# A change to a kernel

A Trainium2 kernel in Tile for eight cores. Each change is traced through the code before it is run; then its result is given, and at the end why.

## The reference

~~~python
import math
import jax, jax.numpy as jnp
from jax import lax
import numpy as np
D_MODEL = 1024
BATCH = 1
SEQ = 2048
DEPTH = 1
N_HEADS = 16
HEAD_DIM = D_MODEL // N_HEADS
N_MIXERS = 2
CHUNK = 64
LEFT_CHUNKS = 8
BAND = (LEFT_CHUNKS + 1) * CHUNK
REL_CLIP = 128
N_REL = (CHUNK - 1) + REL_CLIP + 1
Q_BLOCK = 128
D_FF = int(math.ceil(D_MODEL * 8 / 3 / 256) * 256)
N_A_LAYERS = (DEPTH + N_MIXERS - 1) // N_MIXERS
RMS_EPS = 1e-6
kernel_name = "hybrid_chunkattn_stickbreak_trunk"
def rms_norm(x, g):
    xf = x.astype(jnp.float32)
    y = xf * lax.rsqrt(jnp.mean(xf * xf, axis=-1, keepdims=True) + RMS_EPS)
    return (y * g.astype(jnp.float32)).astype(x.dtype)
def split_heads(h, w_qkv):
    b, s, _ = h.shape
    qkv = (h @ w_qkv).reshape(b, s, 3, N_HEADS, HEAD_DIM)
    qkv = jnp.transpose(qkv, (2, 0, 3, 1, 4))
    return qkv[0], qkv[1], qkv[2]
def merge_heads(o):
    b, h, s, d = o.shape
    return jnp.transpose(o, (0, 2, 1, 3)).reshape(b, s, h * d)
def chunk_relpos_attention(h, w_qkv, w_o, rel_bias):
    b, s, _ = h.shape
    n_chunks = s // CHUNK
    q, k, v = split_heads(h, w_qkv)
    i_idx = np.arange(CHUNK)[:, None]
    j_idx = np.arange(BAND)[None, :]
    rel = np.clip(LEFT_CHUNKS * CHUNK + i_idx - j_idx, -(CHUNK - 1), REL_CLIP) + (CHUNK - 1)
    bias = jnp.take(rel_bias, jnp.asarray(rel, dtype=jnp.int32), axis=1).astype(jnp.float32)
    scale = 1.0 / math.sqrt(HEAD_DIM)
    outs = []
    for c in range(n_chunks):
        k0 = max(0, (c - LEFT_CHUNKS) * CHUNK)
        k1 = (c + 1) * CHUNK
        n_keys = k1 - k0
        q_blk = q[:, :, c * CHUNK:(c + 1) * CHUNK]
        sc = jnp.einsum('bhqd,bhkd->bhqk', q_blk, k[:, :, k0:k1]).astype(jnp.float32) * scale
        sc = sc + bias[None, :, :, BAND - n_keys:]
        p = jax.nn.softmax(sc, axis=-1).astype(v.dtype)
        outs.append(jnp.einsum('bhqk,bhkd->bhqd', p, v[:, :, k0:k1]))
    o = jnp.concatenate(outs, axis=2)
    return merge_heads(o) @ w_o
def stick_breaking_attention(h, w_qkv, w_o):
    b, s, _ = h.shape
    q, k, v = split_heads(h, w_qkv)
    scale = 1.0 / math.sqrt(HEAD_DIM)
    outs = []
    for qb in range(s // Q_BLOCK):
        n_keys = (qb + 1) * Q_BLOCK
        q_blk = q[:, :, qb * Q_BLOCK:(qb + 1) * Q_BLOCK]
        z = jnp.einsum('bhqd,bhkd->bhqk', q_blk, k[:, :, :n_keys]).astype(jnp.float32) * scale
        t_pos = qb * Q_BLOCK + np.arange(Q_BLOCK)
        causal = jnp.asarray((np.arange(n_keys)[None, :] < t_pos[:, None])[None, None])
        log_keep = jnp.where(causal, jax.nn.log_sigmoid(-z), 0.0)
        suffix = lax.cumsum(log_keep, axis=3, reverse=True) - log_keep
        a = jnp.where(causal, jnp.exp(jax.nn.log_sigmoid(z) + suffix), 0.0).astype(v.dtype)
        outs.append(jnp.einsum('bhqk,bhkd->bhqd', a, v[:, :, :n_keys]))
    o = jnp.concatenate(outs, axis=2)
    return merge_heads(o) @ w_o
def swiglu(h, w_gate, w_up, w_down):
    return (jax.nn.silu(h @ w_gate) * (h @ w_up)) @ w_down
def setup_float32(seed: int = 0) -> dict:
    key = jax.random.key(0)
    ks = jax.random.split(key, 12)
    d, f = D_MODEL, D_FF
    nrm = lambda k, shape, fan: jax.random.normal(k, shape, jnp.float32) * (fan ** -0.5)
    gain = lambda k: 1.0 + 0.02 * jax.random.normal(k, (DEPTH, d), jnp.float32)
    return {
        "x": jax.random.normal(ks[0], (BATCH, SEQ, d), jnp.float32),
        "g_pre_mix": gain(ks[1]),
        "g_post_mix": gain(ks[2]),
        "w_qkv": nrm(ks[3], (DEPTH, d, 3 * d), d),
        "w_o": nrm(ks[4], (DEPTH, d, d), d),
        "rel_bias": 0.5 * jax.random.normal(ks[5], (N_A_LAYERS, N_HEADS, N_REL), jnp.float32),
        "g_pre_ffn": gain(ks[6]),
        "g_post_ffn": gain(ks[7]),
        "w_gate": nrm(ks[8], (DEPTH, d, f), d),
        "w_up": nrm(ks[9], (DEPTH, d, f), d),
        "w_down": nrm(ks[10], (DEPTH, f, d), f),
    }
def reference_float32(x, g_pre_mix, g_post_mix, w_qkv, w_o, rel_bias, g_pre_ffn, g_post_ffn, w_gate, w_up, w_down):
    for i in range(DEPTH):
        h = rms_norm(x, g_pre_mix[i])
        if i % N_MIXERS == 0:
            m = chunk_relpos_attention(h, w_qkv[i], w_o[i], rel_bias[i // N_MIXERS])
        else:
            m = stick_breaking_attention(h, w_qkv[i], w_o[i])
        x = x + rms_norm(m, g_post_mix[i])
        h = rms_norm(x, g_pre_ffn[i])
        x = x + rms_norm(swiglu(h, w_gate[i], w_up[i], w_down[i]), g_post_ffn[i])
    return x
_drawn_inputs = setup_float32
def setup_float32(seed=0):
    import zlib
    import numpy as np
    out = dict(_drawn_inputs(seed))
    spreads = {}
    factors = {'g_post_mix': 3.414, 'g_pre_ffn': 3.305, 'g_post_ffn': 4.957}
    for name, (base, spread) in spreads.items():
        noise = np.random.default_rng([zlib.crc32(name.encode()), seed]).standard_normal(out[name].shape)
        drawn = base * np.exp(spread * noise) if base else spread * noise
        out[name] = __import__('jax').numpy.asarray(drawn.astype(out[name].dtype))
    for name, factor in factors.items():
        out[name] = (out[name] * factor).astype(out[name].dtype)
    return out
def setup_inputs():
    return {k: jnp.asarray(v).astype(jnp.bfloat16) for k, v in setup_float32(0).items()}
def reference(**inputs):
    out = reference_float32(**{k: v.astype(jnp.float32) for k, v in inputs.items()})
    return jax.tree.map(lambda v: v.astype(jnp.bfloat16), out)
~~~

## The kernel

This version passes the check below. Lines that stand in the diff are not repeated here, as marked.

~~~python
import numpy as np
import concourse.bass as bass
import concourse.tile as tile
from concourse import mybir
from concourse.libnrt import (
    PhysicalAddress,
    get_dma_mask_from_physical,
    logical_to_physical_core_id,
)
BF = mybir.dt.bfloat16
F32 = mybir.dt.float32
ACT = mybir.ActivationFunctionType
ALU = mybir.AluOpType
EPS = 1e-6
H = 16
FF = 2816
NF = 22
def input_shard_spec():
    return {"x": (None, ("core_a", "core_b", "hbm"), None)}
def _peer(arm, r):
    lg = arm.logical - arm.logical % 8 + r
    me = logical_to_physical_core_id(arm.logical, arm.node_id_4, trn_type="TRN2")
    phys = logical_to_physical_core_id(lg, arm.node_id_4, trn_type="TRN2")
    pa = PhysicalAddress.from_phys(phys)
    return dict(
        pid=pa.pnc,
        routing_id=pa.rid,
        dma_engine_mask=get_dma_mask_from_physical(me, phys),
    )
def _inc(arm, src):
    lg = arm.logical - arm.logical % 8 + src
    me = logical_to_physical_core_id(arm.logical, arm.node_id_4, trn_type="TRN2")
    phys = logical_to_physical_core_id(lg, arm.node_id_4, trn_type="TRN2")
    return bin(get_dma_mask_from_physical(phys, me)).count("1")
def kernel(tc, ins, outs):
    nc = tc.nc
    out = outs[0]
    x_d, wqkv_d, wo_d = ins["x"], ins["w_qkv"], ins["w_o"]
    GROUPS = [list(range(8))]
    POOL, SP = mybir.EngineType.Pool, mybir.EngineType.SP
    from contextlib import ExitStack
    es = ExitStack()
    with es:
        sb = es.enter_context(tc.sbuf_pool(name="sb", bufs=1))
        dr = es.enter_context(
            tc.tile_pool(name="dr", bufs=1, space=bass.MemoryType.DRAM)
        )
        ps = es.enter_context(tc.psum_pool(name="ps", bufs=1))
        def T(name, shape, dtype, offset):
            return sb.tile(shape, dtype, name=name, offset=offset)
        WK, WV, WQ, WO, GA, UP, REST = 0, 16384, 32768, 49152, 65536, 110592, 155648
        cur = [REST]
        def R(name, shape, dtype):
            n = int(np.prod(shape[1:])) * (4 if dtype == F32 else 2)
            o = cur[0]
            cur[0] += (n + 31) // 32 * 32
            t = T(name, shape, dtype, o)
            return t
        wk = T("wk", [128, 8, 1024], BF, WK)
        wv = T("wv", [128, 8, 1024], BF, WV)
        wq = T("wq", [128, 8, 1024], BF, WQ)
        wo = T("wo", [128, 8, 1024], BF, WO)
        x_sb = R("x_sb", [128, 2, 1024], BF)
        act0_off = cur[0]
        cur[0] += 5632
        hT = T("hT", [128, 8, 256], BF, act0_off)
        x2 = [x_sb[:, i, :] for i in range(2)]
        gpm = R("gpm", [128, 1024], BF)
        qbd_off = cur[0]
        qbd = R("qbd", [128, 2, 8, 2, 128], BF)
        kt_own = R("kt_own", [128, 8, 256], BF)
# ... lines 72 to 77 stand in the diff
        gT = R("gT", [128, 16], F32)
        stat = R("stat", [128, 64], F32)
# ... lines 80 to 163 stand in the diff
                    nc.tensor.matmul(
# ... lines 165 to 188 stand in the diff
            else:
# ... lines 190 to 196 stand in the diff
                        rhs=wv[:, k, n * 512 : (n + 1) * 512], start=(k == 0), stop=(k == 7),
                    )
                dst = v_own[:, t, n * 8 : (n + 1) * 8, 0:64]
                src = va[:].rearrange("p (h d) -> p h d", d=64)
                if n:
# ... lines 202 to 217 stand in the diff
            for arm in tc.SwitchCoreId([POOL], n=256):
                rank = arm.logical % 8
                if rank == 7:
                    cc.wait_entry_barrier(synchronizes=[kt_halo[:], v_halo[:]])
                for i, (own, halo) in enumerate(((kt_own, kt_halo), (v_own, v_halo))):
# ... lines 223 to 235 stand in the diff
            return kt_own[:, m, (i - 4) * 128 : (i - 3) * 128]
        def v_tile(i, h):
# ... lines 238 to 352 stand in the diff
            with tc.collective(
                replica_groups=GROUPS, shared_outs=[recv[rt][:]], sems=1, alternate_barrier_sems=True
            ) as cc:
                for arm in tc.SwitchCoreId([POOL, SP], n=256):
                    rank = arm.logical % 8
                    if rank:
                        cc.remote_dma(
                            recv[rt][:, rank - 1, :], oo[rt][:], remote_sem=cc.sems[0], **_peer(arm, 0)
                        )
                    else:
                        nc.sync.dma_start(out=out_v[:, 0, rt, :], in_=oo[rt][:])
                        inc = sum(_inc(arm, s) for s in range(1, 8))
# ... lines 365 to 395 stand in the diff
~~~

## The check

Each version is built for the chip and then run in the instruction-level simulator with its race detector on. The run must end, and the outputs must be finite and agree with the reference within bounds. A version can fail by a data race, a semaphore race, a deadlock, NaN or inf, wrong values, a read of memory that it has not written, or a refusal by the build. The simulator fills memory that was never written with NaN and refuses most reads of bytes that still belong to an earlier tile. Tile gives a tile its slot at its first write; tiles of one tag take their slots in the order in which the code first writes them, while other ready work may be reordered; a deadlock over slots is found when the kernel is built. The race detector takes semaphore waits and drains, with what follows from them, as order. Queue order serves between TensorE's matmuls and transposes, except in the row-tile case below; on another engine it does not order a compute instruction's write after an earlier compute instruction's read, whatever the distance. It also counts as data races, when nothing orders them, two engines on one PSUM bank and 32-partition quadrant, reads included; two matmuls from different row tiles of one tiling mode into one bank and quadrant; and two Pool instructions in which different Q7 cores both read or both write the same 16 partitions, the cores being counted from each operand's start partition. A wait on an engine's compute instruction covers its earlier compute instructions. Most reads of SBUF or PSUM bytes last written under another tensor's name are refused, padding included.

## Change 1, to the kernel above

~~~diff
--- before.py
+++ after.py
@@ -72,6 +72,7 @@
         kt_halo = R("kt_halo", [128, 2, 8, 256], BF)
         v_own = R("v_own", [128, 2, H, 65], BF)
         v_halo = R("v_halo", [128, 2, 2, H, 65], BF)
+        eb_off = cur[0]
         eb = R("eb", [128, H, 2, 128], BF)
         ident = R("ident", [128, 128], BF)
         anti = R("anti", [128, 128], BF)
@@ -80,84 +81,80 @@
         eps_t = R("eps_t", [128, 1], F32)
         mhalf = R("mhalf", [128, 1], F32)
         assert cur[0] <= 212800, cur[0]
+        def after(inst, *others):
+            for o in others:
+                tc.add_manual_dep(
+                    inst.ins, o.ins.name,
+                    mybir.DependencyInfo(mybir.DependencyClass.Sync, mybir.DependencyReason.DATA),
+                    reason="bound the loads in flight",
+                )
+        stream = []
+        def load(dst, src, ahead=3):
+            d = nc.sync.dma_start(out=dst, in_=src)
+            if len(stream) >= ahead:
+                after(d, stream[-ahead])
+            stream.append(d)
+        rb = T("rb", [H, 192], BF, GA)
+        ext = T("ext", [H, 384], BF, GA + 512)
+        nb = T("nb", [H, 1], F32, GA + 2048)
+        graw = T("graw", [16, 128], BF, GA + 4096)
         x_v = x_d[0].rearrange("(t p) c -> p t c", p=128)
+        wqkv_v = wqkv_d[0].rearrange("(k p) c -> p k c", p=128)
         nc.sync.dma_start(out=x_sb[:, 0, :], in_=x_v[:, 0, :])
         nc.scalar.dma_start(out=x_sb[:, 1, :], in_=x_v[:, 1, :])
-        wqkv_v = wqkv_d[0].rearrange("(k p) c -> p k c", p=128)
-        for w, c0 in ((wk, 1024), (wv, 2048), (wq, 0)):
-            for k0 in (0, 4):
-                nc.sync.dma_start(
-                    out=w[:, k0 : k0 + 4, :],
-                    in_=wqkv_v[:, k0 : k0 + 4, c0 : c0 + 1024],
-                )
-        wo_v = wo_d[0].rearrange("(k p) c -> p k c", p=128)
-        nc.sync.dma_start(out=wo[:], in_=wo_v)
+        for k0 in (0, 4):
+            nc.sync.dma_start(out=wk[:, k0 : k0 + 4, :], in_=wqkv_v[:, k0 : k0 + 4, 1024:2048])
+        nc.gpsimd.dma_start(out=rb[:], in_=ins["rel_bias"][0])
+        nc.gpsimd.dma_start(
+            out=graw[0:8, :], in_=ins["g_pre_mix"][0].rearrange("(a b) -> a b", b=128)
+        )
+        nc.gpsimd.dma_start(
+            out=graw[8:16, :], in_=ins["g_pre_ffn"][0].rearrange("(a b) -> a b", b=128)
+        )
+        nc.vector.memset(mhalf[:], -0.5)
+        nc.gpsimd.memset(anti[:], 0.0)
+        nc.gpsimd.affine_select(
+            out=anti[:], in_=anti[:], compare_op=ALU.not_equal, fill=1.0, base=-127,
+            pattern=[[1, 128]], channel_multiplier=1,
+        )
         nc.gpsimd.memset(ident[:], 0.0)
         nc.gpsimd.affine_select(
             out=ident[:], in_=ident[:], compare_op=ALU.not_equal, fill=1.0, base=0,
             pattern=[[-1, 128]], channel_multiplier=1,
         )
-        nc.gpsimd.memset(anti[:], 0.0)
-        nc.gpsimd.affine_select(
-            out=anti[:], in_=anti[:], compare_op=ALU.not_equal, fill=1.0, base=-127,
-            pattern=[[1, 128]], channel_multiplier=1,
-        )
-        nc.vector.memset(eps_t[:], EPS)
-        nc.vector.memset(mhalf[:], -0.5)
-        rb = T("rb", [H, 192], BF, GA)
-        ext = T("ext", [H, 384], BF, GA + 512)
-        nb = T("nb", [H, 1], F32, GA + 2048)
-        nc.scalar.dma_start(out=rb[:], in_=ins["rel_bias"][0])
-        nc.gpsimd.memset(ext[:], 1.0)
-        nc.vector.tensor_scalar(nb[:], rb[:, 191:192], -1.0, None, ALU.mult)
-        nc.scalar.activation(ext[:, 64:256], rb[:], ACT.Exp, bias=nb[:], scale=1.0)
-        nc.vector.tensor_copy(ext[:, 0:64], ext[:, 64:65].to_broadcast([H, 64]))
-        ext_d = dr.tile([H, 384], BF, name="ext_d")
-        nc.scalar.dma_start(out=ext_d[:], in_=ext[:])
-        graw = T("graw", [16, 128], BF, GA + 4096)
-        nc.scalar.dma_start(
-            out=graw[0:8, :], in_=ins["g_pre_mix"][0].rearrange("(a b) -> a b", b=128)
-        )
-        nc.scalar.dma_start(
-            out=graw[8:16, :], in_=ins["g_pre_ffn"][0].rearrange("(a b) -> a b", b=128)
-        )
-        exd = ext_d[:]
-        for h in range(H):
-            nc.scalar.dma_start(
-                out=eb[:, h, :, :],
-                in_=bass.AP(exd.tensor, exd.offset + h * 384, [[1, 128], [128, 2], [1, 128]]),
-            )
-        nc.scalar.dma_start(out=gpm[:], in_=ins["g_post_mix"][0].partition_broadcast(128))
-        nc.gpsimd.memset(kt_halo[:], 0.0)
-        nc.gpsimd.memset(v_halo[:], 0.0)
-        nc.gpsimd.memset(v_own[:, :, :, 64:65], 1.0)
-        nc.gpsimd.memset(qbd[:], 0.0)
+        nc.vector.memset(kt_halo[:], 0.0)
+        nc.vector.memset(v_halo[:], 0.0)
         nstat = [0]
         def st_col():
             c = nstat[0]
             nstat[0] += 1
             return stat[:, c : c + 1]
-        def rstd_of(parts):
-            r = st_col()
-            s = parts[0]
-            if len(parts) > 1:
-                s2 = st_col()
-                nc.gpsimd.tensor_tensor(s2, parts[0], parts[1], ALU.add)
-                s = s2
-            e = st_col()
-            nc.gpsimd.tensor_tensor(e, s, eps_t[:], ALU.add)
+        def rstd_of(last, first=None):
+            r, e = st_col(), st_col()
+            if first is None:
+                nc.gpsimd.tensor_scalar(e, last, EPS, None, ALU.add)
+            else:
+                f = st_col()
+                nc.gpsimd.tensor_scalar(f, first, EPS, None, ALU.add)
+                nc.gpsimd.tensor_tensor(e, last, f, ALU.add)
             nc.gpsimd.tensor_tensor(r, e, mhalf[:], ALU.pow)
             return r
-        junk = T("junk", [128, 1024], BF, UP)
-        xn = [T(f"xn{t}", [128, 1024], BF, UP + 2048 * (1 + t)) for t in range(2)]
-        gps = ps.tile([128, 512], F32, name="gps", tag="acc", bufs=4)
+        xn = [T(f"xn{t}", [128, 1024], BF, UP + 2048 * t) for t in range(2)]
+        rs = []
+        for t in range(2):
+            ms = st_col()
+            if t == 0:
+                nc.scalar.activation(xn[t][:], x_sb[:, t, :], ACT.Square, scale=1.0 / 32, accum_out=ms)
+            else:
+                nc.vector.scalar_tensor_tensor(
+                    xn[t][:], x_sb[:, t, :], 1.0 / 1024, x_sb[:, t, :], ALU.mult, ALU.mult, accum_out=ms
+                )
+            rs.append(rstd_of(ms))
+        gps = ps.tile([128, 512], F32, name="gps", tag="o", bufs=2)
         nc.tensor.matmul(gps[:, 0:16], lhsT=graw[:], rhs=ident[0:16, 0:16], start=True, stop=True)
         nc.vector.tensor_copy(gT[:], gps[:, 0:16])
         for t in range(2):
-            ms = st_col()
-            nc.scalar.activation(junk[:], x_sb[:, t, :], ACT.Square, scale=1.0 / 32, accum_out=ms)
-            r = rstd_of([ms])
-            nc.vector.tensor_scalar(xn[t][:], x_sb[:, t, :], r, None, ALU.mult)
+            nc.vector.tensor_scalar(xn[t][:], x_sb[:, t, :], rs[t], None, ALU.mult)
             for k0 in (0, 4):
                 tp = ps.tile([128, 4, 128], F32, name="tp", tag="st", bufs=3)
                 for k in range(4):
@@ -165,24 +162,52 @@
                         tp[:, k, :], lhsT=xn[t][:, (k0 + k) * 128 : (k0 + k + 1) * 128],
                         rhs=anti[:], start=True, stop=True,
                     )
-                nc.vector.tensor_tensor(
-                    hT[:, k0 : k0 + 4, t * 128 : (t + 1) * 128], tp[:],
-                    gT[:, k0 : k0 + 4].unsqueeze(2).to_broadcast([128, 4, 128]), ALU.mult,
-                )
+                if k0:
+                    for k in range(4):
+                        nc.scalar.activation(
+                            hT[:, 4 + k, t * 128 : (t + 1) * 128], tp[:, k], ACT.Copy,
+                            scale=gT[:, 4 + k : 5 + k],
+                        )
+                else:
+                    nc.vector.tensor_tensor(
+                        hT[:, k0 : k0 + 4, t * 128 : (t + 1) * 128], tp[:],
+                        gT[:, k0 : k0 + 4].unsqueeze(2).to_broadcast([128, 4, 128]), ALU.mult,
+                    )
+        nc.gpsimd.memset(ext[:], 1.0)
+        nc.vector.tensor_scalar(nb[:], rb[:, 191:192], -1.0, None, ALU.mult)
+        nc.scalar.activation(ext[:, 64:256], rb[:], ACT.Exp, bias=nb[:], scale=1.0)
+        nc.vector.tensor_copy(ext[:, 0:64], ext[:, 64:65].to_broadcast([H, 64]))
+        for w, c0 in ((wv, 2048), (wq, 0)):
+            for k0 in (0, 4):
+                load(w[:, k0 : k0 + 4, :], wqkv_v[:, k0 : k0 + 4, c0 : c0 + 1024], 9)
+        ext_d = dr.tile([H, 384], BF, name="ext_d")
+        nc.gpsimd.dma_start(out=ext_d[:], in_=ext[:])
+        exd = ext_d[:]
+        load(eb[:], bass.AP(exd.tensor, exd.offset, [[1, 128], [384, H], [1, 256]]))
+        nc.gpsimd.memset(eb[0:64, :, 0, 0:64], 0.0)
+        nc.vector.memset(qbd[:], 0.0)
+        nc.gpsimd.memset(v_own[:, :, :, 64:65], 1.0)
         wg = T("wg", [128, 8, FF], BF, GA)
         wu = T("wu", [128, 8, FF], BF, UP)
+        wo_v = wo_d[0].rearrange("(k p) c -> p k c", p=128)
+        for k0 in (0, 4):
+            load(wo[:, k0 : k0 + 4], wo_v[:, k0 : k0 + 4])
+        load(gpm[:], ins["g_post_mix"][0].partition_broadcast(128))
         g_v = ins["w_gate"][0].rearrange("(k p) c -> p k c", p=128)
         u_v = ins["w_up"][0].rearrange("(k p) c -> p k c", p=128)
-        for c0 in range(0, FF, 704):
-            nc.sync.dma_start(out=wg[:, :, c0 : c0 + 704], in_=g_v[:, :, c0 : c0 + 704])
-            nc.sync.dma_start(out=wu[:, :, c0 : c0 + 704], in_=u_v[:, :, c0 : c0 + 704])
-        kacc = [ps.tile([128, 2, 256], F32, name="kacc", tag="acc", bufs=4) for _ in range(4)]
-        for dt in range(8):
-            for k in range(8):
-                nc.tensor.matmul(
-                    kacc[dt // 2][:, dt % 2, :], lhsT=wk[:, k, dt * 128 : (dt + 1) * 128],
-                    rhs=hT[:, k, :], start=(k == 0), stop=(k == 7),
-                )
+        for c0 in range(0, FF, 352):
+            load(wg[:, :, c0 : c0 + 352], g_v[:, :, c0 : c0 + 352])
+            load(wu[:, :, c0 : c0 + 352], u_v[:, :, c0 : c0 + 352])
+        kacc = [
+            ps.tile([128, 2, 256], F32, name="kacc", tag="acc" if j < 3 else "st", bufs=3) for j in range(4)
+        ]
+        for k0 in (0, 4):
+            for dt in range(8):
+                for k in range(k0, k0 + 4):
+                    nc.tensor.matmul(
+                        kacc[dt // 2][:, dt % 2, :], lhsT=wk[:, k, dt * 128 : (dt + 1) * 128],
+                        rhs=hT[:, k, :], start=(k == 0), stop=(k == 7), skip_group_check=True,
+                    )
         for j in range(4):
             if j % 2:
                 nc.scalar.copy(kt_own[:, 2 * j : 2 * j + 2, :], kacc[j][:])
@@ -190,7 +215,7 @@
                 nc.vector.tensor_copy(kt_own[:, 2 * j : 2 * j + 2, :], kacc[j][:])
         for t in range(2):
             for n in range(2):
-                va = ps.tile([128, 512], F32, name="va", tag="acc", bufs=4)
+                va = ps.tile([128, 512], F32, name="va", tag="acc", bufs=3)
                 for k in range(8):
                     nc.tensor.matmul(
                         va[:], lhsT=hT[:, k, t * 128 : (t + 1) * 128],
@@ -202,16 +227,6 @@
                     nc.scalar.copy(dst, src)
                 else:
                     nc.vector.tensor_copy(dst, src)
-        for m in range(8):
-            qa = ps.tile([128, 512], F32, name="qa", tag="acc", bufs=4)
-            for k in range(8):
-                nc.tensor.matmul(
-                    qa[:, 0:256], lhsT=wq[:, k, m * 128 : (m + 1) * 128], rhs=hT[:, k, :],
-                    start=(k == 0), stop=(k == 7),
-                )
-            qv = qa[:, 0:256].rearrange("p (t q) -> p t q", q=128)[:, :, ::-1]
-            nc.vector.tensor_scalar(qbd[0:64, :, m, 0, :], qv[0:64], 0.125, None, ALU.mult)
-            nc.scalar.mul(qbd[64:128, :, m, 1, :], qv[64:128], 0.125)
         with tc.collective(
             replica_groups=GROUPS, shared_outs=[kt_halo[:], v_halo[:]], sems=2, alternate_barrier_sems=True
         ) as cc:
@@ -223,13 +238,28 @@
                     for d in (1, 2):
                         if rank + d < 8:
                             cc.remote_dma(
-                                halo[:, 2 - d],
-                                own[:], remote_sem=cc.sems[i], **_peer(arm, rank + d),
+                                halo[:, 2 - d], own[:], remote_sem=cc.sems[i], **_peer(arm, rank + d),
                             )
                 for i, halo in enumerate((kt_halo, v_halo)):
                     inc = sum(_inc(arm, rank - d) for d in (1, 2) if rank - d >= 0)
                     if inc:
-                        cc.wait_inc(cc.sems[i], inc, acquire=[halo[:]])
+                        cc.wait_inc(cc.sems[i], inc, acquire=[halo[:]], expected_ns=7000)
+        PB = [T(f"P{j}", [128, 5, 2, 128], BF, WK + 2560 * j) for j in range(4)]
+        On = T("On", [128, 1024], BF, WK + 10240)
+        OT = T("OT", [128, 8, 128], BF, WK + 12288)
+        mg = T("mg", [128, 1024], BF, WK + 14336)
+        linv = [R(f"linv{i}", [128, H], F32) for i in range(2)]
+        th = [R(f"th{j}", [128, 2, 128], F32) for j in range(2)]
+        def q_proj(m):
+            qa = ps.tile([128, 512], F32, name="qa", tag="acc", bufs=3)
+            for k in range(8):
+                nc.tensor.matmul(
+                    qa[:, 0:256], lhsT=wq[:, k, m * 128 : (m + 1) * 128], rhs=hT[:, k, :],
+                    start=(k == 0), stop=(k == 7),
+                )
+            qv = qa[:, 0:256].rearrange("p (t q) -> p t q", q=128)[:, :, ::-1]
+            nc.vector.tensor_scalar(qbd[0:64, :, m, 0, :], qv[0:64], 0.125, None, ALU.mult)
+            nc.vector.tensor_scalar(qbd[64:128, :, m, 1, :], qv[64:128], 0.125, None, ALU.mult)
         def kt_tile(i, m):
             if i < 4:
                 return kt_halo[:, i // 2, m, (i % 2) * 128 : (i % 2 + 1) * 128]
@@ -238,115 +268,110 @@
             if i < 4:
                 return v_halo[:, i // 2, i % 2, h, :]
             return v_own[:, i - 4, h, :]
-        PB = [T(f"P{j}", [128, 5, 2, 128], BF, WK + 2560 * j) for j in range(3)]
-        On = T("On", [128, 1024], BF, WK + 7680)
-        OT = T("OT", [128, 8, 128], BF, WK + 9728)
-        mg = T("mg", [128, 1024], BF, WK + 11776)
-        junk2 = T("junk2", [128, 1024], BF, WK + 13824)
-        h2 = T("h2", [128, 1024], BF, WQ + 12288)
-        h2T = [T(f"h2T{i}", [128, 8, 128], BF, WQ + 14336 if i == 0 else WQ + 12288) for i in range(2)]
-        linv = [R(f"linv{i}", [128, H], F32) for i in range(2)]
-        def attention(qt):
-            for m in range(8):
-                P = PB[m % 3]
-                for lo, n in ((3, 2), (1, 2), (0, 1)):
-                    s = ps.tile([128, 2, 2, 128], F32, name="s", tag="st", bufs=3)
-                    for j in range(n):
-                        nc.tensor.matmul(
-                            s[:, j], lhsT=kt_tile(qt + lo + j, m), rhs=qbd[:, qt, m],
-                            start=True, stop=True,
-                        )
-                    nc.scalar.activation(P[:, lo : lo + n], s[:, 0:n], ACT.Exp)
-                ebv = eb[:, 2 * m : 2 * m + 2, ::-1, :].rearrange("p h t q -> p t h q")
-                nc.vector.tensor_tensor(P[:, 3:5], P[:, 3:5], ebv, ALU.mult)
-                nc.gpsimd.memset(P[0:64, 4, :, 0:64], 0.0)
-                nc.gpsimd.memset(P[64:128, 0, :, 64:128], 0.0)
-                if m % 2 == 0:
-                    o = ps.tile([128, 4, 65], F32, name="o", tag="o", bufs=1)
-                for a in range(2):
-                    for t in range(5):
-                        nc.tensor.matmul(
-                            o[:, 2 * (m % 2) + a, :], lhsT=P[:, t, a, :], rhs=v_tile(qt + t, 2 * m + a),
-                            start=(t == 0), stop=(t == 4),
-                        )
-                if m % 2:
-                    g = m // 2
-                    lv = linv[qt][:, 4 * g : 4 * g + 4]
-                    nc.vector.reciprocal(lv, o[:, :, 64:65].rearrange("p h o -> p (h o)"))
-                    nc.vector.tensor_tensor(
-                        On[:, g * 256 : (g + 1) * 256].rearrange("p (h d) -> p h d", d=64),
-                        o[:, :, 0:64], lv.unsqueeze(2).to_broadcast([128, 4, 64]), ALU.mult,
-                    )
+        npb = [0]
+        pbuf = {}
+        def scores(qt, m):
+            P = pbuf[qt, m] = PB[npb[0] % 4]
+            npb[0] += 1
+            for lo, n in ((3, 2), (1, 2), (0, 1)):
+                s = ps.tile([128, 2, 2, 128], F32, name="s", tag="st", bufs=3)
+                for j in range(n):
+                    nc.tensor.matmul(
+                        s[:, j], lhsT=kt_tile(qt + lo + j, m), rhs=qbd[:, qt, m], start=True, stop=True,
+                    )
+                nc.scalar.activation(P[:, lo : lo + n], s[:, 0:n], ACT.Exp)
+            ebv = eb[:, 2 * m : 2 * m + 2, ::-1, :].rearrange("p h t q -> p t h q")
+            nc.vector.tensor_tensor(P[:, 3:5], P[:, 3:5], ebv, ALU.mult)
+            nc.gpsimd.memset(P[64:128, 0, :, 64:128], 0.0)
+        ops = {}
+        def pv(qt, m):
+            P = pbuf[qt, m]
+            if m % 2 == 0:
+                ops[qt] = ps.tile([128, 4, 65], F32, name="o", tag="o", bufs=2)
+            o = ops[qt]
+            for a in range(2):
+                for i, t in enumerate((3, 4, 1, 2, 0)):
+                    nc.tensor.matmul(
+                        o[:, 2 * (m % 2) + a, :], lhsT=P[:, t, a, :], rhs=v_tile(qt + t, 2 * m + a),
+                        start=(i == 0), stop=(i == 4),
+                    )
+            if m % 2:
+                g = m // 2
+                lv = linv[qt][:, 4 * g : 4 * g + 4]
+                nc.vector.reciprocal(lv, o[:, :, 64:65].rearrange("p h o -> p (h o)"))
+                nc.vector.tensor_tensor(
+                    On[:, g * 256 : (g + 1) * 256].rearrange("p (h d) -> p h d", d=64),
+                    o[:, :, 0:64], lv.unsqueeze(2).to_broadcast([128, 4, 64]), ALU.mult,
+                )
         def out_proj(qt):
-            tp = ps.tile([128, 8, 128], BF, name="tpo", tag="st", bufs=3)
-            for k in range(8):
-                nc.tensor.transpose(tp[:, k, :], On[:, k * 128 : (k + 1) * 128], ident[:])
-            nc.vector.tensor_copy(OT[:, 0:4], tp[:, 0:4])
-            nc.scalar.copy(OT[:, 4:8], tp[:, 4:8])
+            for half in range(2):
+                tp = ps.tile([128, 4, 128], BF, name="tpo", tag="acc", bufs=3)
+                for k in range(4):
+                    nc.tensor.transpose(tp[:, k, :], On[:, (4 * half + k) * 128 : (4 * half + k + 1) * 128], ident[:])
+                nc.vector.tensor_copy(OT[:, 4 * half : 4 * half + 4], tp[:])
             parts = []
             for n in range(2):
-                ma = ps.tile([128, 512], F32, name="ma", tag="acc", bufs=4)
+                ma = ps.tile([128, 512], F32, name="ma", tag="acc", bufs=3)
                 for k in range(8):
                     nc.tensor.matmul(
                         ma[:], lhsT=OT[:, k, :], rhs=wo[:, k, n * 512 : (n + 1) * 512],
                         start=(k == 0), stop=(k == 7),
                     )
                 c = st_col()
-                nc.scalar.activation(junk2[:, n * 512 : (n + 1) * 512], ma[:], ACT.Square, scale=1.0 / 32, accum_out=c)
-                nc.vector.tensor_tensor(
-                    mg[:, n * 512 : (n + 1) * 512], ma[:], gpm[:, n * 512 : (n + 1) * 512], ALU.mult
-                )
+                sl = slice(n * 512, (n + 1) * 512)
+                nc.scalar.activation(h2[:, sl], ma[:], ACT.Square, scale=1.0 / 32, accum_out=c)
+                nc.vector.tensor_tensor(mg[:, sl], ma[:], gpm[:, sl], ALU.mult)
                 parts.append(c)
-            r = rstd_of(parts)
+            r = rstd_of(parts[1], parts[0])
             nc.vector.scalar_tensor_tensor(x2[qt], mg[:], r, x_sb[:, qt, :], ALU.mult, ALU.add)
             c = st_col()
-            nc.scalar.activation(junk2[:], x2[qt], ACT.Square, scale=1.0 / 32, accum_out=c)
-            r2 = rstd_of([c])
+            nc.scalar.activation(h2[:], x2[qt], ACT.Square, scale=1.0 / 32, accum_out=c)
+            r2 = rstd_of(c)
             nc.vector.tensor_scalar(h2[:], x2[qt], r2, None, ALU.mult)
-            tp2 = ps.tile([128, 8, 128], BF, name="tp2", tag="st", bufs=3)
-            for k in range(8):
-                nc.tensor.transpose(tp2[:, k, :], h2[:, k * 128 : (k + 1) * 128], ident[:])
-            nc.vector.tensor_tensor(
-                h2T[qt][:], tp2[:], gT[:, 8:16].unsqueeze(2).to_broadcast([128, 8, 128]), ALU.mult
+        def ffn_in(qt):
+            for half in range(2):
+                tp2 = ps.tile([128, 4, 128], BF, name="tp2", tag="acc", bufs=3)
+                for k in range(4):
+                    nc.tensor.transpose(tp2[:, k, :], h2[:, (4 * half + k) * 128 : (4 * half + k + 1) * 128], ident[:])
+                nc.vector.tensor_tensor(
+                    h2T[qt][:, 4 * half : 4 * half + 4], tp2[:],
+                    gT[:, 8 + 4 * half : 12 + 4 * half].unsqueeze(2).to_broadcast([128, 4, 128]), ALU.mult,
+                )
+        nth = [0]
+        def ffn_up(rt, j):
+            a = ps.tile([128, 2, 2, 128], F32, name="gu", tag="acc", bufs=3)
+            for gi, w in enumerate((wg, wu)):
+                for c in range(2):
+                    f = 2 * j + c
+                    for k in range(8):
+                        nc.tensor.matmul(
+                            a[:, gi, c, :], lhsT=w[:, k, f * 128 : (f + 1) * 128], rhs=h2T[rt][:, k, :],
+                            start=(k == 0), stop=(k == 7),
+                        )
+            t = th[nth[0] % 2]
+            nth[0] += 1
+            nc.scalar.activation(t[:], a[:, 0], ACT.Tanh, scale=0.5)
+            nc.vector.scalar_tensor_tensor(t[:], t[:], 1.0, a[:, 0], ALU.add, ALU.mult)
+            nc.vector.scalar_tensor_tensor(
+                act[rt][:, 2 * j : 2 * j + 2, :], t[:], 0.5, a[:, 1], ALU.mult, ALU.mult
             )
-        act = [None, None]
-        act[0] = T("act0", [128, NF, 128], BF, act0_off)
-        th = [R(f"th{j}", [128, 2, 128], F32) for j in range(2)]
-        def ffn_up(rt):
-            for j in range(NF // 2):
-                a = ps.tile([128, 2, 2, 128], F32, name="gu", tag="acc", bufs=4)
-                for gi, w in enumerate((wg, wu)):
-                    for c in range(2):
-                        f = 2 * j + c
-                        for k in range(8):
-                            nc.tensor.matmul(
-                                a[:, gi, c, :], lhsT=w[:, k, f * 128 : (f + 1) * 128], rhs=h2T[rt][:, k, :],
-                                start=(k == 0), stop=(k == 7),
-                            )
-                tht = tut = th[j % 2]
-                nc.scalar.activation(tht[:], a[:, 0], ACT.Tanh, scale=0.5)
-                nc.vector.scalar_tensor_tensor(tut[:], tht[:], 1.0, a[:, 0], ALU.add, ALU.mult)
-                nc.vector.scalar_tensor_tensor(
-                    act[rt][:, 2 * j : 2 * j + 2, :], tut[:], 0.5, a[:, 1], ALU.mult, ALU.mult
-                )
+        def wdt(f):
+            return (wd_k[:, f] if f < 8 else wd_v[:, f - 8] if f < 16 else wd_q[:, f - 16])
         def ffn_down(rt):
             order = list(range(8, NF)) + list(range(8))
-            ya = [ps.tile([128, 512], F32, name="ya", tag="acc", bufs=4) for _ in range(2)]
-            for i, f in enumerate(order):
-                for n in range(2):
-                    nc.tensor.matmul(
-                        ya[n][:], lhsT=act[rt][:, f, :], rhs=wd[f][:, n * 512 : (n + 1) * 512],
-                        start=(i == 0), stop=(i == NF - 1),
-                    )
             parts = []
             for n in range(2):
+                sl = slice(n * 512, (n + 1) * 512)
+                ya = ps.tile([128, 512], F32, name="ya", tag="acc", bufs=3)
+                for i, f in enumerate(order):
+                    nc.tensor.matmul(
+                        ya[:], lhsT=act[rt][:, f, :], rhs=wdt(f)[:, sl], start=(i == 0), stop=(i == NF - 1),
+                    )
                 c = st_col()
-                nc.scalar.activation(junk3[:, n * 512 : (n + 1) * 512], ya[n][:], ACT.Square, scale=1.0 / 32, accum_out=c)
-                nc.vector.tensor_tensor(
-                    yg[:, n * 512 : (n + 1) * 512], ya[n][:], gpf[:, n * 512 : (n + 1) * 512], ALU.mult
-                )
+                nc.scalar.activation(junk3[:, sl], ya[:], ACT.Square, scale=1.0 / 32, accum_out=c)
+                nc.vector.tensor_tensor(yg[:, sl], ya[:], gpf[:, sl], ALU.mult)
                 parts.append(c)
-            r = rstd_of(parts)
+            r = rstd_of(parts[1], parts[0])
             nc.vector.scalar_tensor_tensor(oo[rt][:], yg[:], r, x2[rt], ALU.mult, ALU.add)
         def gather(rt):
             out_v = out[0].rearrange("(r t p) c -> p r t c", t=2, p=128)
@@ -365,31 +390,60 @@
                         cc.wait_entry_barrier(synchronizes=[recv[rt][:]])
                         cc.wait_inc(cc.sems[0], inc, acquire=[recv[rt][:]])
                         nc.sync.dma_start(out=out_v[:, 1:8, rt, :], in_=recv[rt][:])
-        attention(0)
+        for m in range(8):
+            q_proj(m)
+            scores(0, m)
+            if m >= 2:
+                pv(0, m - 2)
+        wd_v = T("wd_v", [128, 8, 1024], BF, WV)
+        wd_q = T("wd_q", [128, 6, 1024], BF, WQ)
+        d_v = ins["w_down"][0].rearrange("(f p) c -> p f c", p=128)
+        for f in range(0, 8, 2):
+            load(wd_v[:, f : f + 2], d_v[:, 8 + f : 10 + f])
+        for f in range(0, 6, 2):
+            load(wd_q[:, f : f + 2], d_v[:, 16 + f : 18 + f])
+        h2 = T("h2", [128, 1024], BF, WQ + 12288)
+        h2T = [T("h2T0", [128, 8, 128], BF, WQ + 14336), None]
+        act = [T("act0", [128, NF, 128], BF, act0_off), None]
+        scores(1, 0)
+        pv(0, 6)
+        scores(1, 1)
+        pv(0, 7)
+        scores(1, 2)
         out_proj(0)
-        attention(1)
-        act[1] = T("act1", [128, NF, 128], BF, qbd_off)
+        pv(1, 0)
+        scores(1, 3)
+        pv(1, 1)
+        scores(1, 4)
+        ffn_in(0)
+        ju = 0
+        for m in range(2, 8):
+            if m < 5:
+                scores(1, m + 3)
+            ffn_up(0, ju)
+            ju += 1
+            pv(1, m)
+        out_proj(1)
+        h2T[1] = T("h2T1", [128, 8, 128], BF, eb_off + 5632)
+        for j in range(ju, 9):
+            ffn_up(0, j)
+        ffn_in(1)
+        wd_k = T("wd_k", [128, 8, 1024], BF, WK)
+        for f in range(0, 8, 2):
+            load(wd_k[:, f : f + 2], d_v[:, f : f + 2])
+        act[1] = T("act1", [128, NF, 128], BF, eb_off)
         gpf = T("gpf", [128, 1024], BF, qbd_off + 5632)
+        load(gpf[:], ins["g_post_ffn"][0].partition_broadcast(128))
         oo = [T(f"oo{i}", [128, 1024], BF, qbd_off + 7680 + 2048 * i) for i in range(2)]
         yg = T("yg", [128, 1024], BF, qbd_off + 11776)
         junk3 = T("junk3", [128, 1024], BF, qbd_off + 13824)
-        recv = [None, None]
-        wd = [None] * NF
-        d_v = ins["w_down"][0].rearrange("(f p) c -> p f c", p=128)
-        for f in range(8, NF):
-            wd[f] = T(f"wd{f}", [128, 1024], BF, 2048 * f)
-        for f in range(8, NF):
-            nc.sync.dma_start(out=wd[f][:], in_=d_v[:, f, :])
-        nc.scalar.dma_start(out=gpf[:], in_=ins["g_post_ffn"][0].partition_broadcast(128))
-        ffn_up(0)
-        out_proj(1)
-        for f in range(8):
-            wd[f] = T(f"wd{f}", [128, 1024], BF, 2048 * f)
-            nc.sync.dma_start(out=wd[f][:], in_=d_v[:, f, :])
-        recv[0] = T("recv0", [128, 7, 1024], BF, WO)
+        recv = [T("recv0", [128, 7, 1024], BF, WO), None]
+        ffn_up(0, 9)
+        ffn_up(0, 10)
+        for j in range(NF // 2):
+            ffn_up(1, j)
         ffn_down(0)
         gather(0)
-        ffn_up(1)
+        recv[1] = T("recv1", [128, 7, 1024], BF, GA)
         ffn_down(1)
-        recv[1] = T("recv1", [128, 7, 1024], BF, GA)
         gather(1)
~~~

### Trace

1. The diff in order.
- `eb_off` records the offset of `eb`. `after`/`load` add manual Sync edges between SP loads.
- Start: `rb` and `graw` now load from Pool. `eps_t` loses its memset, and the halo memsets move to Vector.
- `rstd_of(last, first)` uses immediates. `xn` receives the squares as a dump, and `gps` moves to tag `o`.
- `tp`: the k0=4 half is evacuated by ScalarE, one k at a time.
- `eb` is one DMA plus a zero memset. `wo`, `gpm`, `wg`, `wu` go through `load`.
- `kacc`: three tiles under `acc`, one under `st`; loop order is now k0, dt, k with `skip_group_check=True`.
- `q_proj`, `scores`, `pv`, `out_proj`, `ffn_in`, `ffn_up`, `ffn_down` are split and interleaved; `PB` has four buffers.
- `w_down` goes into `wd_v`, `wd_q`, `wd_k`; `h2T1` and `act1` move to `eb_off`.

2. PSUM space. Tags: `acc` 3, `st` 3, `o` 2, which is 8 banks of 8. Each tile is at most 2 KiB: `tp` is 4·128·4 = 2048, `kacc` 2·256·4 = 2048, `o` 4·65·4 = 1040. It fits exactly.

3. Does dropping the `eps_t` memset leave a read of unwritten bytes? `rstd_of` now uses `EPS` as an immediate and `mhalf[:]`, which `nc.vector.memset(mhalf[:], -0.5)` writes first. No printed line reads `eps_t`. With two parts, e = last + (first + EPS), the same sum.

4. The squares in `xn[t]`. ScalarE (t=0) and Vector (t=1) write squares there, then `nc.vector.tensor_scalar(xn[t][:], ...)` overwrites them before the `tp` matmuls read. The mean for t=1 is Σ(x/1024)·x, equal to Σ(x/32)². This is consistent, and Tile orders the WAW. `stat` columns: 6 at the start, 8 per `out_proj`, 5 per `ffn_down`, which is 32 of 64.

5. `eb`. The destination is [128,16,2,128] and the source AP [128,16,256]: 4096 elements per partition on both sides. Element (p,h,b,q) comes from h·384 + p + 128b + q, as in the removed per-head DMA. Whether the builder wants equal ranks is not shown; the counts match. The memset `eb[0:64, :, 0, 0:64]` zeroes what `ebv` (reversed over t) multiplies into t=4, partitions 0–63, queries 0–63: the removed `P[0:64, 4, :, 0:64]` memset. The mask is kept.

6. The `kacc` loop by hand. Tile j holds two accumulation groups in one bank: dt=2j in columns 0–255 and dt=2j+1 in columns 256–511, all 128 partitions, hence all four quadrants.
- k0=0, dt=0: k=0 has `start=(k == 0)` true, clears the bank's bits, overwrites columns 0–255 and sets their bits. k=1,2,3 add.
- k0=0, dt=1: k=0 has start true again. The Trainium skill's PSUM page says that `first_mm` clears the bits over the whole 2 KiB bank on the quadrants written, data left alone. Columns 0–255 keep their partial sum with bits now clear. k=1,2,3 add into columns 256–511.
- dt=2..7 do the same in the other three banks.
- k0=4, dt=0: k=4 has start false. Bits of columns 0–255 are clear, so it overwrites the partial sum for k=0..3. k=5,6,7 add.
- k0=4, dt=1: k=4 finds its bits set and adds; this group is complete.

Does anything re-set the bits of dt=0 before k=4? Only TensorE changes bits, and between them in that bank run only the matmuls of dt=1, on columns 256–511. No.

In the code before, dt=0 ran all eight k before dt=1 began, so the clearing hit a finished sum. `skip_group_check=True` turns off the complaint about the open group; it does not alter the bits.

7. The consequence. For dt=0,2,4,6, `kt_own[:, dt, :]` holds the product over input channels 512–1023 only. The copies `kt_own[:, 2 * j : 2 * j + 2, :]` carry both, and the collective sends them into other cores' `kt_halo`. Each dt is two heads of 64, so eight of sixteen heads get scores from half of the K contraction. The half sum is finite and has about half the variance, so softmax weights differ broadly, and so does the mix. The mix is then normalised and scaled by `g_post_mix` about 3.4, so the error reaches the output in bulk.

8. Does something fail earlier? Slots of `P`: `scores(0,m)` takes m % 4 while `pv(0, m-2)` trails by two. `scores(1,0)` reuses slot 0 after `pv(0,4)`; `scores(1,3)` reuses slot 3 after `pv(0,7)`; `scores(1,4)` slot 0 after `pv(1,0)`; `scores(1,7)` at m=4 slot 3 after `pv(1,3)`. Each reader is emitted before the reuse. For `o`, two slots: `pv(0,6)` and `pv(0,7)` close the last tile of qt 0 before `pv(1,0)` opens one. No cycle appears.

9. Overlaid bytes. `wd_q` is 6·2048 = 12288, so `h2` at WQ+12288 and `h2T0` at WQ+14336 start clear of it and follow `q_proj(7)`. `act1` 5632 and `h2T1` 2048 end at 7680 within the 8192 of `eb`, whose last read is in `scores(1,7)`, before `ffn_in(1)`. `wd_k` over WK follows `out_proj(1)`, the last reader of `P`, `On`, `OT`, `mg`. `recv1` over GA follows all `ffn_up`.

10. Load edges. Each `load` waits on an earlier load of the same SP stream, three back (nine for `wv`/`wq`, never reached with four). Backward edges only. `eb` waits on `ext_d`, which needs `rb` and ScalarE, neither behind a later load. `wg` waits for `graw`, `rb` and `ext`, whose readers are emitted earlier. No hang.

11. Forecast. The one certain fault is the interleaving of two groups per bank in the `kacc` loop: even dt lose their first half on every schedule, with no error raised and finite numbers. The build and run should end, and the comparison should fail. The small residue of doubt is the rank of the `eb` DMA operands.

Verdict before the run: it gives wrong values (chance of passing: 4 in 100).

### Result

The version gave wrong values.

~~~text
AssertionError: relative error 5.502404e-01 > 2e-2
assert 0.5502404148949758 < 0.02
~~~

## Trying a fix

Step 6 found this fault: in the `kacc` loop the second group's `start=(k == 0)` reaches an open first group. The relative error 5.502404e-01 against 2e-2 fits finite half sums in even dt. The repair can give each bank one clearing start, keeping the k0 halves.

~~~diff
--- before.py
+++ after.py
@@ -207,5 +207,5 @@
                     nc.tensor.matmul(
                         kacc[dt // 2][:, dt % 2, :], lhsT=wk[:, k, dt * 128 : (dt + 1) * 128],
-                        rhs=hT[:, k, :], start=(k == 0), stop=(k == 7), skip_group_check=True,
+                        rhs=hT[:, k, :], start=(k == 0 and dt % 2 == 0), stop=(k == 7), skip_group_check=True,
                     )
         for j in range(4):
~~~

The even dt clears the bank's bits once. The odd dt then finds its own columns clear, overwrites at k=0 and adds afterwards, and the even partial sum keeps its bits for k=4. The new dependence is that even k=0 runs before odd k=0; both have the same inputs ready, and the even one comes first in the code. PSUM space and slots do not change. The remaining risk is a smaller fault hidden under the large error. Chance of passing: 88 in 100.

The patched version passed the check.

The run confirms that one clearing start per bank is enough: the comparison now passes, though the patched version was not run on a chip. The patch cures the fault in the arithmetic and adds no wait. It keeps the `k0` halves, so nothing of the change is given up. It rests on the even `dt` issuing k=0 before the odd one, which is the order of the code. No other printed loop has the slip.

## Why change 1 failed

The rule that decides the case is on the Trainium skill's PSUM page: a clearing start reaches the whole bank on the quadrants written, and a later matmul without it overwrites where the bit is clear. Before the change the same `start` was safe because each `dt` finished all eight k before the next began. A chip would be harmed too: the page reports this overwrite as measured on trn2, with no error raised. This kernel on a chip: not run.

The trace in hindsight. The forecast and its cause were right; step 6 decided it, by running dt=0 and dt=1 through both values of `k0`.

Step 9 has one false phrase: "`out_proj(1)`, the last reader of `P`, `On`, `OT`, `mg`". `out_proj` reads `On`, `OT` and `mg`; the last reader of `P` is `pv(1,7)`, emitted just before it, so the overlay by `wd_k` still closes.

Step 6 guessed the effect of `skip_group_check=True` from its name; the argument stays in the patched version, whose values are right. The doubt in steps 5 and 11 about the ranks of the `eb` DMA is settled: the failing version ran to a comparison and the patched version keeps that line.

To carry over. When a matmul loop is reordered so that two accumulation groups in one PSUM bank and quadrant are open together, follow the `has_written` bits through each `start`: of these groups' matmuls, only the first one issued in that bank and quadrant may set it, and the groups need disjoint columns.
